# A change to a kernel

A Trainium2 kernel in Tile for eight cores. Each change is traced through the code before it is run; then its result is given, and at the end why.

## The inputs

From the reference program:

~~~python
D_MODEL = 1024
BATCH = 1
SEQ = 512
DEPTH = 2
N_A_LAYERS = DEPTH // 2
N_B_LAYERS = DEPTH - N_A_LAYERS
D_FF = 256 * ((8 * D_MODEL // 3 + 255) // 256)
CONV_WIDTH = 3
HEAD_DIM = 64
N_HEADS = D_MODEL // (2 * HEAD_DIM)
Q_BLOCK = 128
EPS = 1e-6
LAMBDA_STD = 0.1
kernel_name = "yoco_shortconv_diffattn_macaron"
_drawn_inputs = setup_float32
def setup_float32(seed: int = 0) -> dict:
    key = jax.random.key(0)
    ks = jax.random.split(key, 20)
    f32 = jnp.float32
    nrm = lambda k, shape, fan_in: jax.random.normal(k, shape, f32) * (fan_in ** -0.5)
    return {
        "x": jax.random.normal(ks[0], (BATCH, SEQ, D_MODEL), f32),
        "g_norm": 1.0 + 0.02 * jax.random.normal(ks[1], (DEPTH, 6, D_MODEL), f32),
        "w_ffn_gate": nrm(ks[2], (DEPTH, 2, D_MODEL, D_FF), D_MODEL),
        "w_ffn_up": nrm(ks[3], (DEPTH, 2, D_MODEL, D_FF), D_MODEL),
        "w_ffn_down": nrm(ks[4], (DEPTH, 2, D_FF, D_MODEL), D_FF),
        "w_conv_in": nrm(ks[5], (N_A_LAYERS, D_MODEL, 3 * D_MODEL), D_MODEL),
        "w_conv": nrm(ks[6], (N_A_LAYERS, CONV_WIDTH, D_MODEL), CONV_WIDTH),
        "w_conv_out": nrm(ks[7], (N_A_LAYERS, D_MODEL, D_MODEL), D_MODEL),
        "g_kv": 1.0 + 0.02 * jax.random.normal(ks[8], (D_MODEL,), f32),
        "w_kv": nrm(ks[9], (D_MODEL, 2 * D_MODEL), D_MODEL),
        "w_q": nrm(ks[10], (N_B_LAYERS, D_MODEL, D_MODEL), D_MODEL),
        "lambda_q1": LAMBDA_STD * jax.random.normal(ks[11], (N_B_LAYERS, HEAD_DIM), f32),
        "lambda_k1": LAMBDA_STD * jax.random.normal(ks[12], (N_B_LAYERS, HEAD_DIM), f32),
        "lambda_q2": LAMBDA_STD * jax.random.normal(ks[13], (N_B_LAYERS, HEAD_DIM), f32),
        "lambda_k2": LAMBDA_STD * jax.random.normal(ks[14], (N_B_LAYERS, HEAD_DIM), f32),
        "g_subln": 1.0 + 0.02 * jax.random.normal(ks[15], (N_B_LAYERS, 2 * HEAD_DIM), f32),
        "w_o": nrm(ks[16], (N_B_LAYERS, D_MODEL, D_MODEL), D_MODEL),
    }
def setup_float32(seed=0):
    import zlib
    import numpy as np
    out = dict(_drawn_inputs(seed))
    spreads = {}
    factors = {'g_kv': 3.571, 'lambda_k2': 2.741, 'g_subln': 5.225}
    for name, (base, spread) in spreads.items():
        noise = np.random.default_rng([zlib.crc32(name.encode()), seed]).standard_normal(out[name].shape)
        drawn = base * np.exp(spread * noise) if base else spread * noise
        out[name] = __import__('jax').numpy.asarray(drawn.astype(out[name].dtype))
    for name, factor in factors.items():
        out[name] = (out[name] * factor).astype(out[name].dtype)
    return out
def setup_inputs():
    return {k: jnp.asarray(v).astype(jnp.bfloat16) for k, v in setup_float32(0).items()}
~~~

## The kernel

This version passes the check below. Parts that the changes do not touch are left out, as marked.

~~~python
import math
import concourse.bass as bass
from concourse import masks, mybir
BF = mybir.dt.bfloat16
F32 = mybir.dt.float32
ACT = mybir.ActivationFunctionType
ALU = mybir.AluOpType
AX = mybir.AxisListType
NCORES = 8
S = 512
D = 1024
KB = D // 128
FFC = 352
FFP = 384
NCH = 4
CT = S // NCH
OT = CT // NCORES
EPS = 1e-6
LAMBDA_INIT = 0.8 - 0.6 * math.exp(-0.3 * 1)
NEG = -1e30
CORES = ("core_a", "core_b", "hbm")
def input_shard_spec():
    return {
        "w_ffn_gate": (None, None, None, CORES),
        "w_ffn_up": (None, None, None, CORES),
        "w_ffn_down": (None, None, CORES, None),
        "w_conv_out": (None, CORES, None),
        "w_q": (None, None, CORES),
        "w_o": (None, CORES, None),
        "w_conv": (None, None, CORES),
    }
AFTER = {"PE": 0.20, "DVE": 0.14, "ACT": 0.15, "POOL": 0.15, "SP": 0.0, "DMA": 0.4}
class Slot:
    def __init__(self, tag, make):
        self.tag, self.make, self.tile, self.users = tag, make, None, 0
    def __getitem__(self, key):
        return self.tile[key]
class Op:
    __slots__ = ("eng", "dur", "fn", "deps", "prio", "seq", "takes", "uses", "start", "end", "lag", "earliest", "sem")
class Plan:
    def __init__(self, capacity):
        self.ops, self.capacity = [], capacity
        self.writer, self.readers = {}, {}
    def op(self, eng, dur, fn, reads=(), writes=(), prio=0.0, after=(), lag=0.0):
        o = Op()
        o.eng, o.dur, o.fn, o.prio, o.seq = eng, dur, fn, prio, len(self.ops)
        o.lag, o.start, o.end, o.earliest = lag, None, None, 0.0
        deps = {id(d): d for d in after}
        o.takes, o.uses = [], []
        for v in (*reads, *writes):
            if isinstance(v, Slot) and v not in o.uses:
                o.uses.append(v)
                if not v.users:
                    o.takes.append(v)
                v.users += 1
        for v in reads:
            if v in self.writer:
                deps[id(self.writer[v])] = self.writer[v]
            self.readers.setdefault(v, []).append(o)
        for v in writes:
            if v in self.writer and self.writer[v] is not o:
                deps[id(self.writer[v])] = self.writer[v]
            for r in self.readers.pop(v, ()):
                if r is not o:
                    deps[id(r)] = r
            self.writer[v] = o
        o.deps = list(deps.values())
        self.ops.append(o)
        return o
    def schedule(self):
# ... lines 71 to 74 left out
        for o in self.ops:
            waits[o] = len(o.deps)
            for d in o.deps:
                users.setdefault(d, []).append(o)
# ... lines 79 to 83 left out
        while remaining:
            progress = False
            for eng, todo in cand.items():
# ... lines 87 to 117 left out
                for u in users.get(o, ()):
                    waits[u] -= 1
                    if not waits[u]:
                        t = u.earliest
                        for d in u.deps:
# ... lines 123 to 129 left out
            times += [t for todo in cand.values() for t, _ in todo if t > now + 1e-9]
            if not times:
                print([(o.seq,o.eng,o.prio,[v.tag for v in o.uses],[d.seq for d in o.deps if d.end is None]) for o in self.ops if o.end is None][:12])
                print(free, [(e, [(o.prio, [v.tag for v in o.takes]) for _, o in t]) for e, t in cand.items()])
            assert times, "the plan cannot run"
            now = min(times)
# ... lines 136 to 138 left out
        self.makespan = max(clock.values())
        return order
def kernel(tc, ins, outs):
    nc = tc.nc
    out = outs[0]
    groups = [list(range(NCORES))]
    x_in = ins["x"][0]
    CAP = {"gu": 4, "dn": 3, "st": 1, "part": 3, "hid": 3, "sg": 2, "gs": 2, "f": 3, "sq": 3, "r": 4, "h": 4,
           "hk": 3, "cs": 2, "z": 2, "bz": 2, "p": 2, "a": 2, "aT": 2, "sm": 4, "osq": 2, "ors": 2, "on": 2, "vT": 2,
           "junk": 2, "xn": 2, "ft": 2}
    plan = Plan(CAP)
    with (
        tc.sbuf_pool(name="const", bufs=1) as cp,
        tc.sbuf_pool(name="work", bufs=1) as wp,
        tc.psum_pool(name="ps", bufs=1) as pp,
    ):
        pid = nc.sync.partition_id()
        def slot(tag, shape, dt, name):
            pool = pp if tag in ("gu", "dn", "st") else wp
            return Slot(tag, lambda: pool.tile(shape, dt, name=name, tag=tag, bufs=CAP[tag]))
        def const(shape, dt, name):
            return cp.tile(shape, dt, name=name)
        def pe(n, cols=128):
            return n * max(cols / 1.95, 25.0) / 1000
        def act(n, sbuf=False, ptr=False):
            return ((n + (112 if sbuf else 61)) / 1.2 + (95 if ptr else 0)) / 1000
        def dve(n):
            return (n + 66) / 0.96 / 1000
        def pool_tt(n):
            return 0.18 + n * 1.8 / 1000
        nc.scalar.preload_act_table_set("natural_log_exp_and_others")
        epst = const([128, 1], F32, "epst")
        nc.vector.memset(epst[:], EPS)
        tiny = const([128, 1], F32, "tiny")
        nc.vector.memset(tiny[:], 2.0 ** -64)
        nl64 = const([128, 1], F32, "nl64")
        nc.vector.memset(nl64[:], -64.0 * math.log(2.0))
        ones_d = const([128, 128], BF, "ones_d")
        nc.vector.memset(ones_d[:], 1.0 / D)
        ones_v = const([128, 128], BF, "ones_v")
        nc.vector.memset(ones_v[:], 1.0 / 128)
        prow = const([128, 128], BF, "prow")
        nc.vector.memset(prow[:], 0.0)
        cu = const([128, 2 + S], F32, "cu")
        nc.vector.memset(cu[:, 0:2], 0.0)
        qp = [const([128, 2, CT], BF, f"qp{c}") for c in range(NCH)]
        for c in range(NCH):
            nc.vector.memset(qp[c][:], 0.0)
        wg, wu, wd = [], [], []
        for f in range(4):
            wg.append(const([128, KB, FFP], BF, f"wg{f}"))
            wu.append(const([128, KB, FFP], BF, f"wu{f}"))
            wd.append(const([128, 3, D], BF, f"wd{f}"))
        xt = [const([128, D], BF, f"xt{c}") for c in range(NCH)]
        xown = const([NCH * OT, D], BF, "xown")
        lam_in = const([128, 4, 64], BF, "lam_in")
        wci = const([128, KB, 3, 128], BF, "wci")
        wco = const([128, D], BF, "wco")
        wkv = const([128, KB, 2, 128], BF, "wkv")
        wq = const([128, KB, 128], BF, "wq")
        wo = const([128, D], BF, "wo")
        gcol = const([128, 128], F32, "gcol")
        lprod = const([128, 2, 64], F32, "lprod")
        lsum = const([128, 2], F32, "lsum")
        lexp = const([128, 2], F32, "lexp")
        nlam = const([128, 1], F32, "nlam")
        rs_buf = [[const([128, NCORES, KB * OT], BF, f"rs{p}_{c}") for c in range(NCH)] for p in range(2)]
        ag_buf = [[const([128, NCORES, KB * OT], BF, f"ag{p}_{c}") for c in range(NCH)] for p in range(2)]
        kv_buf = [const([128, NCORES, KB * OT], BF, f"kv_{c}") for c in range(NCH)]
        h0 = [const([128, KB, CT], BF, f"h0_{c}") for c in range(NCH)]
        xres = [const([128, KB, OT], F32, f"xres{c}") for c in range(NCH)]
        kT = const([128, S], BF, "kT")
        vv = const([128, NCH, 128], BF, "vv")
        ident = const([128, 128], BF, "ident")
        cmask = const([128, 128], BF, "cmask")
        masks.make_identity(nc, ident[:])
        nc.gpsimd.dma_start(out=prow[0:96, :], in_=ins["g_norm"].rearrange("l i (b f) -> (l i b) f", f=128))
        nc.gpsimd.dma_start(out=prow[96:104, :], in_=ins["g_kv"].rearrange("(b f) -> b f", f=128))
        nc.gpsimd.dma_start(out=prow[104:107, :], in_=ins["w_conv"][0])
        nc.gpsimd.dma_start(out=prow[107:108, :], in_=ins["g_subln"][:, :])
        masks.make_causal_mask(nc, cmask[:], mask_val=NEG)
        for f in range(4):
            nc.gpsimd.memset(wg[f][:, :, FFC:FFP], 0.0)
            nc.gpsimd.memset(wu[f][:, :, FFC:FFP], 0.0)
            nc.gpsimd.memset(wd[f][96:128, 2, :], 0.0)
        recent = []
        def load(key, us, dst, src, inflight):
            box = {}
            def issue():
                d = nc.sync.dma_start(out=dst, in_=src)
                box["ins"] = d.ins
                if len(recent) >= inflight and inflight:
                    tc.add_manual_dep(d.ins, recent[-inflight].name,
                                      mybir.DependencyInfo(mybir.DependencyClass.Sync, mybir.DependencyReason.DATA),
                                      reason="pace the weight loads")
                recent.append(d.ins)
            after = []
            if inflight and len(loads) >= inflight:
                after = [loads[-inflight]]
            o = plan.op("SP", 0.4, issue, after=after)
            d = plan.op("DMA", us, None, reads=(), writes=(key,), after=(o,), lag=0.9)
            d_start_lag[id(o)] = 0.65
            o.lag = 0.65
            loads.append(d)
        loads, d_start_lag = [], {}
        def load_gu(f, inflight):
            l, i = divmod(f, 2)
            for k in range(0, KB, 4):
                for w, src in ((wg, "w_ffn_gate"), (wu, "w_ffn_up")):
                    load(("w", src, f, k), 1.09, w[f][:, k:k + 4, 0:FFC],
                         ins[src][l, i, k * 128:(k + 4) * 128, :].rearrange("(k p) f -> p k f", p=128), inflight)
        def load_d(f, inflight):
            l, i = divmod(f, 2)
            load(("wd", f, 0), 1.59, wd[f][:, 0:2, :],
                 ins["w_ffn_down"][l, i, 0:256, :].rearrange("(k p) d -> p k d", p=128), inflight)
            load(("wd", f, 2), 0.6, wd[f][0:96, 2, :], ins["w_ffn_down"][l, i, 256:352, :], inflight)
        load(("xt", 0), 0.76, xt[0][:], x_in[0:CT, :], 0)
        load_gu(0, 0)
        for c in range(1, NCH):
            load(("xt", c), 0.76, xt[c][:], x_in[c * CT:(c + 1) * CT, :], 0)
        load_d(0, 0)
        for c in range(NCH):
            load(("xown", c), 0.1, xown[c * OT:(c + 1) * OT, :], x_in[bass.ds(pid * OT + c * CT, OT), :], 0)
        for j in (1, 2, 0):
            load(("wci", j), 1.46, wci[:, :, j, :],
                 ins["w_conv_in"][0].rearrange("(k p) n -> p k n", p=128)[:, :, bass.ds(pid * 128 + j * D, 128)], 3)
        load(("wco",), 0.76, wco[:], ins["w_conv_out"][0], 3)
        load_gu(1, 3)
        load_d(1, 3)
        load_gu(2, 3)
        load_d(2, 3)
        for j in range(2):
            load(("wkv", j), 1.46, wkv[:, :, j, :],
                 ins["w_kv"].rearrange("(k p) n -> p k n", p=128)[:, :, bass.ds(pid * 128 + j * D, 128)], 3)
        load(("wq",), 1.46, wq[:], ins["w_q"][0].rearrange("(k p) n -> p k n", p=128), 3)
        load(("wo",), 0.76, wo[:], ins["w_o"][0], 3)
        for j, n in enumerate(("lambda_q1", "lambda_k1", "lambda_q2", "lambda_k2")):
            load(("lam", j), 0.1, lam_in[:, j, :], ins[n][0].partition_broadcast(128), 3)
        load_gu(3, 3)
        load_d(3, 3)
        gps = slot("gu", [128, 128], BF, "gps")
        plan.op("PE", 0.1, lambda: nc.tensor.transpose(gps[:], prow[:], ident[:]), writes=(gps,)).earliest = 3.5
        def gcols():
            nc.vector.tensor_copy(gcol[:], gps[:])
            for i in (1, 5, 7, 11):
                nc.vector.tensor_scalar(out=gcol[:, i * 8:i * 8 + 8], in0=gcol[:, i * 8:i * 8 + 8],
                                        scalar1=0.5, scalar2=None, op0=ALU.mult)
            nc.vector.tensor_scalar(out=gcol[:, 107:108], in0=gcol[:, 107:108],
                                    scalar1=1.0 - LAMBDA_INIT, scalar2=None, op0=ALU.mult)
        plan.op("DVE", 0.9, gcols, reads=(gps,), writes=("gcol",))
        def gain(idx, n=OT):
            return gcol[:, idx * 8:idx * 8 + 8].unsqueeze(2).to_broadcast([128, KB, n])
        def emit_lambda(prio):
            lv = lam_in[:].rearrange("p (a b) f -> p a b f", a=2)
            def first():
                nc.vector.tensor_tensor(out=lprod[:], in0=lv[:, :, 0, :], in1=lv[:, :, 1, :], op=ALU.mult)
                nc.vector.tensor_reduce(out=lsum[:], in_=lprod[:], axis=AX.X, op=ALU.add)
            def last():
                nc.vector.tensor_tensor(out=nlam[:], in0=lexp[:, 1:2], in1=lexp[:, 0:1], op=ALU.subtract)
                nc.vector.tensor_scalar(out=nlam[:], in0=nlam[:], scalar1=-LAMBDA_INIT, scalar2=None, op0=ALU.add)
            plan.op("DVE", 0.5, first, reads=[("lam", j) for j in range(4)], writes=("lsum",), prio=prio)
            plan.op("ACT", 0.1, lambda: nc.scalar.activation(out=lexp[:], in_=lsum[:], func=ACT.Exp),
                    reads=("lsum",), writes=("lexp",), prio=prio)
            plan.op("DVE", 0.3, last, reads=("lexp",), writes=("nlam",), prio=prio)
# ... lines 303 to 305 left out
        with tc.collective(replica_groups=groups, shared_outs=shared, sems=n_sems) as cc:
            sem_iter = iter(cc.sems)
            def send(reads, key, dst, src, prio, **pattern):
                def issue():
                    sem = next(sem_iter)
                    inc = cc.remote_dma_broadcast_einops(dst, src(), remote_sem=sem, **pattern)
                    cc.wait_inc(sem, inc, acquire=[dst])
                o = plan.op("POOL", 0.08, issue, reads=reads, prio=prio, lag=0.2)
                plan.op("DMA", 0.73, None, reads=reads, writes=(key,), after=(o,), prio=prio)
            def prep(c, prio):
                junk = slot("junk", [128, D], BF, "junk")
                ss = slot("r", [128, OT], F32, "ss")
                xn = slot("xn", [128, D], BF, "xn")
                ps = slot("gu", [128, KB, CT], BF, "xtp")
                plan.op("ACT", 1.05, lambda: nc.scalar.activation(out=junk[:], in_=xt[c][:], func=ACT.Square,
                                                                  accum_out=ss[:, 0:1]),
                        reads=(("xt", c),), writes=(junk, ss), prio=prio)
                plan.op("ACT", 0.1, lambda: nc.scalar.activation(out=ss[:, 1:2], in_=ss[:, 0:1], func=ACT.Ln,
                                                                 scale=1.0 / D, bias=epst[:]), writes=(ss,), prio=prio)
                plan.op("ACT", 0.1, lambda: nc.scalar.activation(out=ss[:, 2:3], in_=ss[:, 1:2], func=ACT.Exp, scale=-0.5),
                        writes=(ss,), prio=prio)
                plan.op("DVE", 0.34, lambda: nc.vector.tensor_scalar(out=xn[:], in0=xt[c][:], scalar1=ss[:, 2:3],
                                                                     scalar2=None, op0=ALU.mult),
                        reads=(("xt", c), ss), writes=(xn,), prio=prio)
                def tr():
                    for k in range(KB):
                        nc.tensor.transpose(ps[:, k, :], xn[:, k * 128:(k + 1) * 128], ident[:])
                plan.op("PE", pe(8) * 1.5, tr, reads=(xn,), writes=(ps,), prio=prio)
                plan.op("DVE", dve(1024), lambda: nc.vector.tensor_tensor(out=h0[c][:], in0=ps[:], in1=gain(0, CT),
                                                                          op=ALU.mult),
                        reads=(ps, "gcol"), writes=(("ag", 0, c),), prio=prio)
            def prep_own(prio):
                ps = slot("gu", [128, KB, NCH * OT], BF, "xop")
                def tr():
                    for k in range(KB):
                        nc.tensor.transpose(ps[:, k, :], xown[:, k * 128:(k + 1) * 128], ident[:NCH * OT, :NCH * OT])
                plan.op("PE", pe(8, 64), tr, reads=[("xown", c) for c in range(NCH)], writes=(ps,), prio=prio)
                for c in range(NCH):
                    plan.op("DVE", dve(128), lambda c=c: nc.vector.tensor_copy(xres[c][:], ps[:, :, c * OT:(c + 1) * OT]),
                            reads=(ps,), writes=(("x", c),), prio=prio)
            def rhs_of(s, c, k):
                if s == 0:
                    return h0[c][:, k, :]
                return ag_buf[(s - 1) % 2][c][:, :, k * OT:(k + 1) * OT]
            def new_dn():
                return [slot("dn", [128, 4, CT], F32, f"dn{i}") for i in range(2)]
            def send_partial(s, c, dn, prio):
                part = slot("part", [128, NCORES, KB, OT], BF, "part")
                def evac(i):
                    pv = part[:].rearrange("p s m t -> p m s t")[:, 4 * i:4 * i + 4]
                    nc.scalar.copy(out=pv, in_=dn[i][:].rearrange("p m (s t) -> p m s t", s=NCORES))
                for i in range(2):
                    plan.op("ACT", act(512), lambda i=i: evac(i), reads=(dn[i],), writes=((part, i), part) if not i else ((part, i),),
                            prio=prio)
                send([(part, 0), (part, 1), part], ("rs", s, c), rs_buf[s % 2][c][:],
                     lambda: part[:].rearrange("p s m t -> p s (m t)"), prio, rearrange="R p S f -> S p R f")
            def out_proj(dn, i, w, rhs, nb):
                for m in range(4 * i, 4 * i + 4):
                    for b in range(nb):
                        nc.tensor.matmul(dn[i][:, m % 4, :], lhsT=w(b, m), rhs=rhs(b), start=b == 0, stop=b == nb - 1)
            def ffn(s, c, f, prio):
                hid = slot("hid", [128, 3, CT], BF, "hid")
                gate = slot("gu", [128, 3, CT], F32, "gate")
                up = slot("gu", [128, 3, CT], F32, "up")
                sg = slot("sg", [128, 3, CT], F32, "sg")
                gs = slot("gs", [128, 3, CT], F32, "gs")
                def mm(dst, w, b, ks):
                    for k in ks:
                        nc.tensor.matmul(dst[:, b, :], lhsT=w[:, k, b * 128:(b + 1) * 128], rhs=rhs_of(s, c, k),
                                         start=k == 0, stop=k == KB - 1)
                for dst, w, src in ((gate, wg[f], "w_ffn_gate"), (up, wu[f], "w_ffn_up")):
                    for b in range(3):
                        plan.op("PE", pe(8), lambda dst=dst, w=w, b=b: mm(dst, w, b, range(KB)),
                                reads=(("ag", s, c), ("w", src, f, 0), ("w", src, f, 4)),
                                writes=(dst, up), prio=prio)
                plan.op("ACT", act(384), lambda: nc.scalar.activation(out=sg[:], in_=gate[:], func=ACT.Exp, scale=-1.0),
                        reads=(gate,), writes=(sg,), prio=prio)
                plan.op("ACT", act(384, True, True), lambda: nc.scalar.activation(
                    out=sg[:], in_=sg[:], func=ACT.Ln, scale=2.0 ** -64, bias=tiny[:]), writes=(sg,), prio=prio)
                plan.op("ACT", act(384, True, True), lambda: nc.scalar.activation(
                    out=sg[:], in_=sg[:], func=ACT.Exp, scale=-1.0, bias=nl64[:]), writes=(sg,), prio=prio)
                plan.op("DVE", dve(384), lambda: nc.vector.tensor_tensor(out=gs[:], in0=gate[:], in1=sg[:], op=ALU.mult),
                        reads=(gate, sg), writes=(gs,), prio=prio)
                plan.op("DVE", dve(384), lambda: nc.vector.tensor_tensor(out=hid[:], in0=up[:], in1=gs[:], op=ALU.mult),
                        reads=(up, gs), writes=(hid,), prio=prio)
                dn = new_dn()
                for i in range(2):
                    plan.op("PE", pe(12), lambda i=i: out_proj(dn, i, lambda b, m: wd[f][:, b, m * 128:(m + 1) * 128],
                                                               lambda b: hid[:, b, :], 3),
                            reads=(hid, ("wd", f, 0), ("wd", f, 2)), writes=(dn[i],) if i else (dn[0], dn[1]), prio=prio)
                send_partial(s, c, dn, prio)
            def conv(s, c, prio):
# ... lines 398 to 401 left out
                bz = slot("bz", [128, CT], BF, "bz")
                def mm(dst, j):
                    for k in range(KB):
                        nc.tensor.matmul(dst(), lhsT=wci[:, k, j, :], rhs=rhs_of(s, c, k), start=k == 0, stop=k == KB - 1)
# ... lines 406 to 409 left out
                plan.op("DVE", dve(128), lambda: nc.vector.tensor_tensor(out=cu[:, 2 + o:2 + o + CT], in0=up[:], in1=cs[:],
                                                                         op=ALU.mult),
                        reads=(up, cs), writes=(("cu", c),), prio=prio)
                def tap(i):
                    src = cu[:, o + i:o + i + CT]
                    w = gcol[:, 104 + i:105 + i]
                    if i == 0:
                        nc.vector.tensor_scalar(out=z[:], in0=src, scalar1=w, scalar2=None, op0=ALU.mult)
                    else:
                        nc.vector.scalar_tensor_tensor(out=z[:], in0=src, scalar=w, in1=z[:], op0=ALU.mult, op1=ALU.add)
# ... lines 420 to 422 left out
                plan.op("DVE", dve(128), lambda: nc.vector.tensor_tensor(out=bz[:], in0=bc[:, 0, :], in1=z[:], op=ALU.mult),
                        reads=(bc, (bc, 0), z), writes=(bz,), prio=prio)
# ... lines 425 to 430 left out
            def kv(c, prio):
                ps = slot("gu", [128, 2, CT], F32, "kvp")
                vps = slot("gu", [128, CT], BF, "vps")
                vT = slot("vT", [128, CT], BF, "vT")
                def mm(j):
                    for k in range(KB):
                        nc.tensor.matmul(ps[:, j, :], lhsT=wkv[:, k, j, :], rhs=kv_buf[c][:, :, k * OT:(k + 1) * OT],
                                         start=k == 0, stop=k == KB - 1)
                plan.op("PE", pe(8), lambda: mm(1), reads=(("kvx", c), ("wkv", 1)), writes=(ps, vps), prio=prio)
                plan.op("PE", pe(8), lambda: mm(0), reads=(("kvx", c), ("wkv", 0)), writes=((ps, 0), ps), prio=prio)
                plan.op("DVE", dve(128), lambda: nc.vector.tensor_copy(vT[:], ps[:, 1, :]), reads=(ps,), writes=(vT,), prio=prio)
                plan.op("ACT", act(128), lambda: nc.scalar.copy(out=kT[:, c * CT:(c + 1) * CT], in_=ps[:, 0, :]),
                        reads=(ps, (ps, 0)), writes=(("k", c),), prio=prio)
                plan.op("PE", pe(1), lambda: nc.tensor.transpose(vps[:], vT[:], ident[:]), reads=(vT,), writes=(vps,), prio=prio)
                plan.op("DVE", dve(128), lambda: nc.vector.tensor_copy(vv[:, c, :], vps[:]), reads=(vps,), writes=(("v", c),),
                        prio=prio)
            def attn(s, c, prio):
                nk = (c + 1) * CT
                qps = slot("gu", [128, CT], F32, "qps")
                def mmq():
                    for k in range(KB):
                        nc.tensor.matmul(qps[:], lhsT=wq[:, k, :], rhs=rhs_of(s, c, k), start=k == 0, stop=k == KB - 1)
# ... lines 453 to 455 left out
                plan.op("DVE", dve(128), lambda: nc.vector.tensor_copy(qp[c][64:128, 1, :], qps[64:128, :]),
                        reads=(qps,), writes=(("q1", c),), prio=prio)
# ... lines 458 to 461 left out
                def scores(j):
                    if c:
                        nc.tensor.matmul(sc[j][:, 0:c * CT], lhsT=qp[c][:, j, :], rhs=kT[:, 0:c * CT], start=True, stop=True)
                    nc.tensor.matmul(sc[j][:, c * CT:nk], lhsT=qp[c][:, j, :], rhs=kT[:, c * CT:nk], start=True, stop=False)
                    nc.tensor.matmul(sc[j][:, c * CT:nk], lhsT=ident[:], rhs=cmask[:], start=False, stop=True)
# ... lines 467 to 470 left out
                    plan.op("DVE", dve(nk), lambda j=j: nc.vector.tensor_reduce(out=mx[:, j:j + 1], in_=sc[j][:, 0:nk],
                                                                                axis=AX.X, op=ALU.max),
                            reads=(sc[j],), writes=((mx, j), mx), prio=prio)
                    plan.op("DVE", dve(2), lambda j=j: nc.vector.tensor_scalar(
                        out=mx[:, 2 + j:3 + j], in0=mx[:, j:j + 1], scalar1=-0.125, scalar2=None, op0=ALU.mult),
                        reads=((mx, j),), writes=((mx, 2 + j), mx), prio=prio)
# ... lines 477 to 480 left out
                def norm():
                    nc.vector.reciprocal(mx[:, 6:8], mx[:, 4:6])
                    nc.vector.tensor_tensor(out=mx[:, 7:8], in0=mx[:, 7:8], in1=nlam[:], op=ALU.mult)
                plan.op("DVE", 0.3, norm, reads=("nlam", (mx, 4), (mx, 5)), writes=((mx, 6), mx), prio=prio)
                plan.op("DVE", (nk / 4 + 120) / 960, lambda: nc.vector.tensor_scalar(
                    out=p[:, 0, 0:nk], in0=p[:, 0, 0:nk], scalar1=mx[:, 6:7], scalar2=None, op0=ALU.mult),
                    reads=((mx, 6), mx), writes=((p, 0), p), prio=prio)
                plan.op("DVE", dve(nk) + 0.06, lambda: nc.vector.scalar_tensor_tensor(
                    out=a[:, 0:nk], in0=p[:, 1, 0:nk], scalar=mx[:, 7:8], in1=p[:, 0, 0:nk], op0=ALU.mult, op1=ALU.add),
                    reads=((mx, 6), mx, (p, 0), (p, 1), p), writes=(a,), prio=prio)
                aps = slot("gu", [128, NCH, CT], BF, "aps")
                ops = slot("gu", [128, CT], F32, "ops")
                aT = slot("aT", [128, NCH, CT], BF, "aT")
                def tr():
                    for kb in range(c + 1):
                        nc.tensor.transpose(aps[:, kb, :], a[:, kb * CT:(kb + 1) * CT], ident[:])
# ... lines 497 to 499 left out
                def av():
                    for kb in range(c + 1):
                        nc.tensor.matmul(ops[:], lhsT=vv[:, kb, :], rhs=aT[:, kb, :], start=kb == 0, stop=kb == c)
# ... lines 503 to 507 left out
                plan.op("ACT", act(128), lambda: nc.scalar.activation(out=osq[:], in_=ops[:], func=ACT.Square),
                        reads=(ops,), writes=(osq,), prio=prio)
                plan.op("PE", pe(1), lambda: nc.tensor.matmul(oms[:], lhsT=ones_v[:], rhs=osq[:], start=True, stop=True),
                        reads=(osq,), writes=(oms,), prio=prio)
                plan.op("ACT", act(128, False, True), lambda: nc.scalar.activation(out=ors[:], in_=oms[:], func=ACT.Ln,
                                                                                   bias=epst[:]),
                        reads=(oms,), writes=(ors,), prio=prio)
                plan.op("ACT", act(128, True), lambda: nc.scalar.activation(out=ors[:], in_=ors[:], func=ACT.Exp, scale=-0.5),
                        writes=(ors,), prio=prio)
                plan.op("DVE", dve(128) + 0.06, lambda: nc.vector.scalar_tensor_tensor(
                    out=on[:], in0=ops[:], scalar=gcol[:, 107:108], in1=ors[:], op0=ALU.mult, op1=ALU.mult),
                    reads=(ops, ors), writes=(on,), prio=prio)
                dn = new_dn()
                for i in range(2):
                    plan.op("PE", pe(4), lambda i=i: out_proj(dn, i, lambda b, m: wo[:, m * 128:(m + 1) * 128],
                                                              lambda b: on[:], 1),
                            reads=(on, ("wo",)), writes=(dn[i],) if i else (dn[0], dn[1]), prio=prio)
                send_partial(s, c, dn, prio)
            def stat(src, dep, prio):
                sq = slot("sq", [128, KB, OT], BF, "sq")
                ps = slot("st", [128, OT], F32, "stp")
                r = slot("r", [128, OT], F32, "r")
                plan.op("ACT", act(128, True), lambda: nc.scalar.activation(out=sq[:], in_=src()[:], func=ACT.Square),
                        reads=(dep,), writes=(sq,), prio=prio)
                def mm():
                    for k in range(KB):
                        nc.tensor.matmul(ps[:], lhsT=ones_d[:], rhs=sq[:, k, :], start=k == 0, stop=k == KB - 1)
                plan.op("PE", pe(8, 16), mm, reads=(sq,), writes=(ps,), prio=prio)
                plan.op("ACT", act(16, False, True), lambda: nc.scalar.activation(out=r[:], in_=ps[:], func=ACT.Ln, bias=epst[:]),
                        reads=(ps,), writes=(r,), prio=prio)
                plan.op("ACT", act(16, True), lambda: nc.scalar.activation(out=r[:], in_=r[:], func=ACT.Exp, scale=-0.5),
                        writes=(r,), prio=prio)
                return r
            def over_blocks(r):
                return r[:].unsqueeze(1).to_broadcast([128, KB, OT])
            POST = {0: 1, 1: 3, 2: 5, 3: 7, 4: 9, 5: 11}
            NEXT = {0: 2, 1: 4, 2: 6, 3: 8, 4: 10}
            def post(s, c, prio):
                rbuf = rs_buf[s % 2][c]
                f = slot("f", [128, KB, OT], F32, "f")
                fg = slot("f", [128, KB, OT], F32, "fg")
                plan.op("DVE", dve(1024), lambda: nc.vector.tensor_reduce(
                    out=f[:].rearrange("p m t -> p (m t)"), in_=rbuf[:].rearrange("p r f -> p f r"), axis=AX.X, op=ALU.add),
                    reads=(("rs", s, c),), writes=(f, fg), prio=prio)
                plan.op("POOL", pool_tt(128), lambda: nc.gpsimd.tensor_tensor(out=fg[:], in0=f[:], in1=gain(POST[s]), op=ALU.mult),
                        reads=(f, "gcol"), writes=(fg,), prio=prio)
                rf = stat(lambda: f, f, prio)
                plan.op("DVE", dve(128), lambda: nc.vector.tensor_tensor(out=fg[:], in0=fg[:], in1=over_blocks(rf), op=ALU.mult),
                        reads=(rf,), writes=(fg,), prio=prio)
                if s == 5:
# ... lines 558 to 560 left out
                    plan.op("DVE", dve(128), lambda: nc.vector.tensor_tensor(out=xb[:], in0=xres[c][:], in1=fg[:], op=ALU.add),
                            reads=(fg, ("x", c)), writes=(xb,), prio=prio)
                    def tr():
                        for k in range(KB):
                            nc.tensor.transpose(ps[:, k, :], xb[:, k, :], ident[:])
                    plan.op("PE", pe(8), tr, reads=(xb,), writes=(ps,), prio=prio)
                    plan.op("DVE", dve(1024), lambda: nc.vector.tensor_copy(ft[:], ps[:].rearrange("t k p -> t (k p)")),
                            reads=(ps,), writes=(ft,), prio=prio)
# ... lines 569 to 572 left out
                plan.op("DVE", dve(128), lambda: nc.vector.tensor_tensor(out=xres[c][:], in0=xres[c][:], in1=fg[:], op=ALU.add),
                        reads=(fg,), writes=(("x", c),), prio=prio)
# ... lines 575 to 580 left out
                plan.op("DVE", dve(128), lambda: nc.vector.tensor_tensor(out=h[:], in0=xg[:], in1=over_blocks(rx), op=ALU.mult),
                        reads=(xg, rx), writes=(h,), prio=prio)
# ... lines 583 to 600 left out
            for s in range(6):
                for c in range(NCH):
                    n = float(NCH * s + c)
                    if s == 1:
                        conv(s, c, n)
                    elif s == 4:
                        if c == 0:
                            emit_lambda(n)
                        attn(s, c, n)
                    else:
                        ffn(s, c, {0: 0, 2: 1, 3: 2, 5: 3}[s], n)
                    post(s, c, n)
            order = plan.schedule()
            print("plan makespan", plan.makespan)
            with tc.manual_schedule():
                for o in order:
                    for v in o.takes:
                        v.tile = v.make()
                    if o.fn is not None:
                        o.fn()
~~~

## The check

Each version is built for the chip and then run in the instruction-level simulator with its race detector on. The run must end, and the outputs must be finite and agree with the reference within bounds. A version can fail by a data race, a semaphore race, a deadlock, NaN or inf, wrong values, a read of memory that it has not written, or a refusal by the build. The simulator fills memory that was never written with NaN and refuses most reads of bytes that still belong to an earlier tile. Tile gives a tile its slot at its first write; tiles of one tag take their slots in the order in which the code first writes them, while other ready work may be reordered; a deadlock over slots is found when the kernel is built.

## Change 1, to the kernel above

~~~diff
--- before.py
+++ after.py
@@ -36,7 +36,7 @@
     def __getitem__(self, key):
         return self.tile[key]
 class Op:
-    __slots__ = ("eng", "dur", "fn", "deps", "prio", "seq", "takes", "uses", "start", "end", "lag", "earliest", "sem")
+    __slots__ = ("eng", "dur", "fn", "deps", "prio", "seq", "takes", "uses", "start", "end", "lag", "earliest", "ret")
 class Plan:
     def __init__(self, capacity):
         self.ops, self.capacity = [], capacity
@@ -44,7 +44,7 @@
     def op(self, eng, dur, fn, reads=(), writes=(), prio=0.0, after=(), lag=0.0):
         o = Op()
         o.eng, o.dur, o.fn, o.prio, o.seq = eng, dur, fn, prio, len(self.ops)
-        o.lag, o.start, o.end, o.earliest = lag, None, None, 0.0
+        o.lag, o.start, o.end, o.earliest, o.ret = lag, None, None, 0.0, None
         deps = {id(d): d for d in after}
         o.takes, o.uses = [], []
         for v in (*reads, *writes):
@@ -143,7 +143,7 @@
     out = outs[0]
     groups = [list(range(NCORES))]
     x_in = ins["x"][0]
-    CAP = {"gu": 4, "dn": 3, "st": 1, "part": 3, "hid": 3, "sg": 2, "gs": 2, "f": 3, "sq": 3, "r": 4, "h": 4,
+    CAP = {"gu": 4, "dn": 3, "st": 1, "part": 3, "hid": 3, "sg": 2, "gs": 2, "f": 3, "sq": 3, "sr": 3, "r": 4, "h": 4,
            "hk": 3, "cs": 2, "z": 2, "bz": 2, "p": 2, "a": 2, "aT": 2, "sm": 4, "osq": 2, "ors": 2, "on": 2, "vT": 2,
            "junk": 2, "xn": 2, "ft": 2}
     plan = Plan(CAP)
@@ -166,7 +166,6 @@
             return (n + 66) / 0.96 / 1000
         def pool_tt(n):
             return 0.18 + n * 1.8 / 1000
-        nc.scalar.preload_act_table_set("natural_log_exp_and_others")
         epst = const([128, 1], F32, "epst")
         nc.vector.memset(epst[:], EPS)
         tiny = const([128, 1], F32, "tiny")
@@ -178,7 +177,9 @@
         ones_v = const([128, 128], BF, "ones_v")
         nc.vector.memset(ones_v[:], 1.0 / 128)
         prow = const([128, 128], BF, "prow")
-        nc.vector.memset(prow[:], 0.0)
+        nc.vector.memset(prow[96:128, :], 0.0)
+        nc.scalar.dma_start(out=prow[0:96, :], in_=ins["g_norm"].rearrange("l i (b f) -> (l i b) f", f=128))
+        nc.scalar.preload_act_table_set("natural_log_exp_and_others")
         cu = const([128, 2 + S], F32, "cu")
         nc.vector.memset(cu[:, 0:2], 0.0)
         qp = [const([128, 2, CT], BF, f"qp{c}") for c in range(NCH)]
@@ -212,72 +213,76 @@
         ident = const([128, 128], BF, "ident")
         cmask = const([128, 128], BF, "cmask")
         masks.make_identity(nc, ident[:])
-        nc.gpsimd.dma_start(out=prow[0:96, :], in_=ins["g_norm"].rearrange("l i (b f) -> (l i b) f", f=128))
-        nc.gpsimd.dma_start(out=prow[96:104, :], in_=ins["g_kv"].rearrange("(b f) -> b f", f=128))
-        nc.gpsimd.dma_start(out=prow[104:107, :], in_=ins["w_conv"][0])
-        nc.gpsimd.dma_start(out=prow[107:108, :], in_=ins["g_subln"][:, :])
+        nc.scalar.dma_start(out=prow[96:104, :], in_=ins["g_kv"].rearrange("(b f) -> b f", f=128))
+        nc.scalar.dma_start(out=prow[104:107, :], in_=ins["w_conv"][0])
+        nc.scalar.dma_start(out=prow[107:108, :], in_=ins["g_subln"][:, :])
         masks.make_causal_mask(nc, cmask[:], mask_val=NEG)
         for f in range(4):
             nc.gpsimd.memset(wg[f][:, :, FFC:FFP], 0.0)
             nc.gpsimd.memset(wu[f][:, :, FFC:FFP], 0.0)
             nc.gpsimd.memset(wd[f][96:128, 2, :], 0.0)
-        recent = []
-        def load(key, us, dst, src, inflight):
-            box = {}
+        def load(key, us, dst, src, gate=None):
             def issue():
                 d = nc.sync.dma_start(out=dst, in_=src)
-                box["ins"] = d.ins
-                if len(recent) >= inflight and inflight:
-                    tc.add_manual_dep(d.ins, recent[-inflight].name,
+                if gate is not None:
+                    tc.add_manual_dep(d.ins, gate.ret.ins.name,
                                       mybir.DependencyInfo(mybir.DependencyClass.Sync, mybir.DependencyReason.DATA),
                                       reason="pace the weight loads")
-                recent.append(d.ins)
-            after = []
-            if inflight and len(loads) >= inflight:
-                after = [loads[-inflight]]
-            o = plan.op("SP", 0.4, issue, after=after)
-            d = plan.op("DMA", us, None, reads=(), writes=(key,), after=(o,), lag=0.9)
-            d_start_lag[id(o)] = 0.65
-            o.lag = 0.65
-            loads.append(d)
-        loads, d_start_lag = [], {}
-        def load_gu(f, inflight):
+            o = plan.op("SP", 0.4, issue, after=(gate,) if gate else (), lag=0.65)
+            plan.op("DMA", us, None, writes=(key,), after=(o,), lag=0.9)
+        def load_gu(f, k, which, gate=None):
             l, i = divmod(f, 2)
-            for k in range(0, KB, 4):
-                for w, src in ((wg, "w_ffn_gate"), (wu, "w_ffn_up")):
-                    load(("w", src, f, k), 1.09, w[f][:, k:k + 4, 0:FFC],
-                         ins[src][l, i, k * 128:(k + 4) * 128, :].rearrange("(k p) f -> p k f", p=128), inflight)
-        def load_d(f, inflight):
+            w, src = ((wg, "w_ffn_gate"), (wu, "w_ffn_up"))[which]
+            load(("w", src, f, k), 1.09, w[f][:, k:k + 4, 0:FFC],
+                 ins[src][l, i, k * 128:(k + 4) * 128, :].rearrange("(k p) f -> p k f", p=128), gate)
+        def load_d(f, j, gate=None):
             l, i = divmod(f, 2)
-            load(("wd", f, 0), 1.59, wd[f][:, 0:2, :],
-                 ins["w_ffn_down"][l, i, 0:256, :].rearrange("(k p) d -> p k d", p=128), inflight)
-            load(("wd", f, 2), 0.6, wd[f][0:96, 2, :], ins["w_ffn_down"][l, i, 256:352, :], inflight)
-        load(("xt", 0), 0.76, xt[0][:], x_in[0:CT, :], 0)
-        load_gu(0, 0)
-        for c in range(1, NCH):
-            load(("xt", c), 0.76, xt[c][:], x_in[c * CT:(c + 1) * CT, :], 0)
+            if not j:
+                load(("wd", f, 0), 1.59, wd[f][:, 0:2, :],
+                     ins["w_ffn_down"][l, i, 0:256, :].rearrange("(k p) d -> p k d", p=128), gate)
+            else:
+                load(("wd", f, 2), 0.6, wd[f][0:96, 2, :], ins["w_ffn_down"][l, i, 256:352, :], gate)
+        def load_x(c):
+            load(("xt", c), 0.76, xt[c][:], x_in[c * CT:(c + 1) * CT, :])
+        def load_cols(key, dst, name, j, gate):
+            w = ins[name][0] if len(ins[name].shape) == 3 else ins[name]
+            load(key, 1.46, dst, w.rearrange("(k p) n -> p k n", p=128)[:, :, bass.ds(pid * 128 + j * D, 128)], gate)
+        load_x(0)
+        for k in (0, 4):
+            for which in range(2):
+                load_gu(0, k, which)
+        load_x(1)
         load_d(0, 0)
+        load_d(0, 1)
+        load_x(2)
+        load_x(3)
         for c in range(NCH):
-            load(("xown", c), 0.1, xown[c * OT:(c + 1) * OT, :], x_in[bass.ds(pid * OT + c * CT, OT), :], 0)
-        for j in (1, 2, 0):
-            load(("wci", j), 1.46, wci[:, :, j, :],
-                 ins["w_conv_in"][0].rearrange("(k p) n -> p k n", p=128)[:, :, bass.ds(pid * 128 + j * D, 128)], 3)
-        load(("wco",), 0.76, wco[:], ins["w_conv_out"][0], 3)
-        load_gu(1, 3)
-        load_d(1, 3)
-        load_gu(2, 3)
-        load_d(2, 3)
-        for j in range(2):
-            load(("wkv", j), 1.46, wkv[:, :, j, :],
-                 ins["w_kv"].rearrange("(k p) n -> p k n", p=128)[:, :, bass.ds(pid * 128 + j * D, 128)], 3)
-        load(("wq",), 1.46, wq[:], ins["w_q"][0].rearrange("(k p) n -> p k n", p=128), 3)
-        load(("wo",), 0.76, wo[:], ins["w_o"][0], 3)
-        for j, n in enumerate(("lambda_q1", "lambda_k1", "lambda_q2", "lambda_k2")):
-            load(("lam", j), 0.1, lam_in[:, j, :], ins[n][0].partition_broadcast(128), 3)
-        load_gu(3, 3)
-        load_d(3, 3)
+            load(("xown", c), 0.1, xown[c * OT:(c + 1) * OT, :], x_in[bass.ds(pid * OT + c * CT, OT), :])
+        LATER = {
+            0: [lambda g: load_cols(("wci", 1), wci[:, :, 1, :], "w_conv_in", 1, g),
+                lambda g: load_cols(("wci", 2), wci[:, :, 2, :], "w_conv_in", 2, g)],
+            1: [lambda g: load_cols(("wci", 0), wci[:, :, 0, :], "w_conv_in", 0, g),
+                lambda g: load(("wco",), 0.76, wco[:], ins["w_conv_out"][0], g)],
+            2: [lambda g: load_gu(1, 0, 0, g), lambda g: load_gu(1, 4, 0, g)],
+            3: [lambda g: load_gu(1, 0, 1, g), lambda g: load_gu(1, 4, 1, g)],
+            4: [lambda g: load_d(1, 0, g)],
+            5: [lambda g: load_d(1, 1, g)],
+            6: [lambda g: load_gu(2, 0, 0, g)],
+            7: [lambda g: load_gu(2, 4, 0, g)],
+            8: [lambda g: load_gu(2, 0, 1, g), lambda g: load_gu(2, 4, 1, g)],
+            9: [lambda g: load_d(2, 0, g), lambda g: load_d(2, 1, g)],
+            10: [lambda g: load_cols(("wkv", 1), wkv[:, :, 1, :], "w_kv", 1, g),
+                 lambda g: load_cols(("wkv", 0), wkv[:, :, 0, :], "w_kv", 0, g)],
+            11: [lambda g: load(("wq",), 1.46, wq[:], ins["w_q"][0].rearrange("(k p) n -> p k n", p=128), g)],
+            12: [lambda g: load(("wo",), 0.76, wo[:], ins["w_o"][0], g)] + [
+                lambda g, j=j, n=n: load(("lam", j), 0.1, lam_in[:, j, :], ins[n][0].partition_broadcast(128), g)
+                for j, n in enumerate(("lambda_q1", "lambda_k1", "lambda_q2", "lambda_k2"))],
+            13: [lambda g: load_gu(3, 0, 0, g), lambda g: load_gu(3, 4, 0, g)],
+            14: [lambda g: load_gu(3, 0, 1, g), lambda g: load_gu(3, 4, 1, g)],
+            15: [lambda g: load_d(3, 0, g), lambda g: load_d(3, 1, g)],
+        }
         gps = slot("gu", [128, 128], BF, "gps")
-        plan.op("PE", 0.1, lambda: nc.tensor.transpose(gps[:], prow[:], ident[:]), writes=(gps,)).earliest = 3.5
+        plan.op("PE", 0.1, lambda: nc.tensor.transpose(gps[:], prow[:], ident[:]), writes=(gps,)).earliest = 2.5
         def gcols():
             nc.vector.tensor_copy(gcol[:], gps[:])
             for i in (1, 5, 7, 11):
@@ -331,9 +336,11 @@
                     for k in range(KB):
                         nc.tensor.transpose(ps[:, k, :], xn[:, k * 128:(k + 1) * 128], ident[:])
                 plan.op("PE", pe(8) * 1.5, tr, reads=(xn,), writes=(ps,), prio=prio)
-                plan.op("DVE", dve(1024), lambda: nc.vector.tensor_tensor(out=h0[c][:], in0=ps[:], in1=gain(0, CT),
-                                                                          op=ALU.mult),
-                        reads=(ps, "gcol"), writes=(("ag", 0, c),), prio=prio)
+                for k in (0, 4):
+                    plan.op("DVE", dve(512), lambda k=k: nc.vector.tensor_tensor(
+                        out=h0[c][:, k:k + 4, :], in0=ps[:, k:k + 4, :],
+                        in1=gcol[:, k:k + 4].unsqueeze(2).to_broadcast([128, 4, CT]), op=ALU.mult),
+                        reads=(ps, "gcol"), writes=(("ag", 0, c, k),), prio=prio)
             def prep_own(prio):
                 ps = slot("gu", [128, KB, NCH * OT], BF, "xop")
                 def tr():
@@ -353,12 +360,14 @@
                 part = slot("part", [128, NCORES, KB, OT], BF, "part")
                 def evac(i):
                     pv = part[:].rearrange("p s m t -> p m s t")[:, 4 * i:4 * i + 4]
-                    nc.scalar.copy(out=pv, in_=dn[i][:].rearrange("p m (s t) -> p m s t", s=NCORES))
+                    return nc.scalar.copy(out=pv, in_=dn[i][:].rearrange("p m (s t) -> p m s t", s=NCORES))
                 for i in range(2):
-                    plan.op("ACT", act(512), lambda i=i: evac(i), reads=(dn[i],), writes=((part, i), part) if not i else ((part, i),),
+                    last = plan.op("ACT", act(512), lambda i=i: evac(i), reads=(dn[i],), writes=((part, i), part) if not i else ((part, i),),
                             prio=prio)
                 send([(part, 0), (part, 1), part], ("rs", s, c), rs_buf[s % 2][c][:],
                      lambda: part[:].rearrange("p s m t -> p s (m t)"), prio, rearrange="R p S f -> S p R f")
+                for ld in LATER.get(NCH * s + c, ()):
+                    ld(last)
             def out_proj(dn, i, w, rhs, nb):
                 for m in range(4 * i, 4 * i + 4):
                     for b in range(nb):
@@ -372,8 +381,12 @@
                 def mm(dst, w, b, ks):
                     for k in ks:
                         nc.tensor.matmul(dst[:, b, :], lhsT=w[:, k, b * 128:(b + 1) * 128], rhs=rhs_of(s, c, k),
-                                         start=k == 0, stop=k == KB - 1)
-                for dst, w, src in ((gate, wg[f], "w_ffn_gate"), (up, wu[f], "w_ffn_up")):
+                                         start=k == 0 and (s > 0 or b == 0), stop=k == KB - 1 and (s > 0 or b == 2))
+                for k in (0, 4) if not s else ():
+                    for dst, w, src in ((gate, wg[f], "w_ffn_gate"), (up, wu[f], "w_ffn_up")):
+                        plan.op("PE", pe(12), lambda dst=dst, w=w, k=k: [mm(dst, w, b, range(k, k + 4)) for b in range(3)],
+                                reads=(("ag", s, c, k), ("w", src, f, k)), writes=(dst, up), prio=prio)
+                for dst, w, src in ((gate, wg[f], "w_ffn_gate"), (up, wu[f], "w_ffn_up")) if s else ():
                     for b in range(3):
                         plan.op("PE", pe(8), lambda dst=dst, w=w, b=b: mm(dst, w, b, range(KB)),
                                 reads=(("ag", s, c), ("w", src, f, 0), ("w", src, f, 4)),
@@ -524,15 +537,19 @@
                             reads=(on, ("wo",)), writes=(dn[i],) if i else (dn[0], dn[1]), prio=prio)
                 send_partial(s, c, dn, prio)
             def stat(src, dep, prio):
-                sq = slot("sq", [128, KB, OT], BF, "sq")
+                sq = slot("sq", [128, OT, KB], F32, "sq")
+                sr = slot("sr", [128, OT], BF, "sr")
                 ps = slot("st", [128, OT], F32, "stp")
                 r = slot("r", [128, OT], F32, "r")
-                plan.op("ACT", act(128, True), lambda: nc.scalar.activation(out=sq[:], in_=src()[:], func=ACT.Square),
-                        reads=(dep,), writes=(sq,), prio=prio)
-                def mm():
-                    for k in range(KB):
-                        nc.tensor.matmul(ps[:], lhsT=ones_d[:], rhs=sq[:, k, :], start=k == 0, stop=k == KB - 1)
-                plan.op("PE", pe(8, 16), mm, reads=(sq,), writes=(ps,), prio=prio)
+                plan.op("ACT", act(128, True), lambda: nc.scalar.activation(
+                    out=sq[:].rearrange("p t m -> p m t"), in_=src()[:], func=ACT.Square),
+                    reads=(dep,), writes=(sq,), prio=prio)
+                def fold():
+                    with nc.allow_low_precision("rounded once per partition, averaged over 128"):
+                        nc.vector.tensor_reduce(out=sr[:], in_=sq[:], axis=AX.X, op=ALU.add)
+                plan.op("DVE", dve(128), fold, reads=(sq,), writes=(sr,), prio=prio)
+                plan.op("PE", 0.03, lambda: nc.tensor.matmul(ps[:], lhsT=ones_d[:], rhs=sr[:], start=True, stop=True),
+                        reads=(sr,), writes=(ps,), prio=prio)
                 plan.op("ACT", act(16, False, True), lambda: nc.scalar.activation(out=r[:], in_=ps[:], func=ACT.Ln, bias=epst[:]),
                         reads=(ps,), writes=(r,), prio=prio)
                 plan.op("ACT", act(16, True), lambda: nc.scalar.activation(out=r[:], in_=r[:], func=ACT.Exp, scale=-0.5),
@@ -617,4 +634,4 @@
                     for v in o.takes:
                         v.tile = v.make()
                     if o.fn is not None:
-                        o.fn()
+                        o.ret = o.fn()
~~~

### Trace

1. The hunks in order.
 - `Op`: field `sem` goes, `ret` comes and starts as None.
 - `CAP`: new tag `sr`, 3 slots.
 - Table preload moves below the first `prow` DMA.
 - `prow`: the memset covers only rows 96:128. Four gain DMAs move from the gpsimd queue to the scalar queue.
 - `load` takes a gate op; `load_gu` and `load_d` are split; `load_x` and `load_cols` are new; `LATER` maps 0..15 to loads.
 - `gps` gets `earliest` 2.5.
 - `prep`: the h0 multiply is split into halves, keys `("ag", 0, c, 0)` and `("ag", 0, c, 4)`.
 - `send_partial`: `evac` returns its instruction and `LATER` loads are planned there.
 - `ffn`: for s = 0 the order is k half, then gate/up, then b, with new start/stop flags.
 - `stat`: `sq` is F32 [128, 16, 8], a Vector fold into bf16 `sr`, one matmul.
 - Emission: `o.ret = o.fn()`.

2. `sem` and `ret`. No printed line uses `o.sem`, and the old constructor never set it. Part of `schedule` is left out, so a use there cannot be excluded. `ret` is declared in the slots and assigned.

3. `prow`. Is any row read by `nc.tensor.transpose(gps[:], prow[:], ident[:])` unwritten? Rows 0..95 come from g_norm (2·6·8 = 96 rows) and rows 96..127 from the memset. Rows 96:104, 104:107 and 107:108 are then overwritten by DMAs emitted after the memset, and Tile tracks that overlap. The memset starts at quadrant boundary 96 with 32 partitions. The DMAs are bf16 to bf16 with no cast, accumulate or transpose, so the scalar queue can issue them: the Trainium skill's DMA page keeps casts and accumulation for GpSimd. All 128 rows are covered.

4. Table preload. It now follows one DMA issue on the scalar queue and still precedes every activation, all of which are emitted later. The order of DMA and preload carries no data.

5. Gate of a load. `gate.ret.ins.name` needs the gate emitted first. The SP op has `after=(gate,)`, so it follows the gate in the plan. The gate is `last`, the i = 1 evac; its lambda returns `evac(i)`, which returns `nc.scalar.copy(...)`. `ret` is therefore set when `issue` runs. Could SP stall for ever? A gated DMA waits on an ACT copy emitted before it, and each wait points backward in one emitted order that respects the plan's dependencies, so these edges make no cycle.

6. Removed pacing. `recent` and `loads` go together with the manual dependency between loads. Each weight has its own constant tile, so no buffer was protected by that pacing.

7. Who writes each weight before its first reader is planned? `op` makes a read edge only if `v in self.writer`, so a load planned after its reader would leave the reader free to be emitted first. `send_partial(s, c)` runs `LATER[4*s + c]`.
 - wci 1, 2 at 0; wci 0 and wco at 1: conv begins at 4.
 - gate/up of f = 1 at 2 and 3, down at 4 and 5: ffn s = 2 begins at 8.
 - f = 2 at 6..9: s = 3 begins at 12.
 - wq at 11, wo and the four lambdas at 12: attention and `emit_lambda` begin at 16.
 - f = 3 at 13..15: s = 5 begins at 20.
 The numbers 4 and 5 occur only if conv calls `send_partial`; its end is left out, though its output must be sent in the same way.

8. `wkv` is planned at 10. `kv(c)` reads `("wkv", 1)` and `("wkv", 0)`. The printed main loop does not call `kv`, so the call sits in left-out lines. If it ran for c = 0 at s = 2, it would be planned at 8, before the writer, and could read unwritten `wkv`. If it runs at s = 3 (12 and later), both halves are known. The original load order put `wkv` after all of f = 2, which suits use during s = 3, but this is not proof. The place stays open.

9. `load_cols`. `w_conv_in` has rank 3 and is indexed by 0; `w_kv` has rank 2 and is used whole. The column slice `bass.ds(pid*128 + j*D, 128)` is the removed one. The destinations match: j = 0..2 for wci, 0..1 for wkv. The loop variables `j` and `n` of the lambda loads are bound as defaults.

10. The h0 halves. k = 0 writes blocks 0..3 with gain columns 0..3; k = 4 writes 4..7 with columns 4..7. Together they are the old `gain(0, CT)`. The old key `("ag", 0, c)` has no writer now; with s = 0 the matmuls read the new keys, and conv works at s = 1.

11. PSUM flags for s = 0. `gate` is 3·128·4 = 1536 bytes, inside one 2 KiB bank. Does one start serve three columns groups? Trip one: b = 0, k = 0 starts, clearing the bank's bits and writing columns 0..127. b = 0, k = 1..3 adds. b = 1, k = 0 has start False, meets clear bits on columns 128..255 and overwrites; k = 1..3 adds. b = 2 does the same. In the second half k = 4..7 adds for every b, with no new start. The last trip is b = 2, k = 7, with stop. The Trainium skill's PSUM page gives exactly this idiom: first flag only on the first matmul in the bank, disjoint columns. An old start per b with this interleaving would have been safe too only with all of K per b; the changed flags fit the new order. `up` has its own bank. For s > 0 both conditions reduce to k == 0 and k == 7.

12. Can the halves be reordered against each other? Every one writes `up` in the plan, so gate 0, up 0, gate 4, up 4 are chained. TensorE matmuls complete in program order. The exponential reads `gate` after gate 4.

13. `gu` slots. The first gate op takes both `gate` and `up`, as the six-op form did, so the 4-slot accounting keeps `up` reserved before its first write. The half split does not add a tile.

14. `stat`. `sq` holds [t, m]; the activation writes it through a [p, m, t] view, shape [128, 8, 16], equal to `src`. The reduce along X sums m, giving [128, 16]. `ones_d` holds 1/1024, and the matmul sums 128 partitions, so the total is the mean over 1024. Rounding each partition's sum to bf16 gives about 2^-9 relative error, averaged over 128 terms. The bf16 output is inside `allow_low_precision`. The matmul takes bf16 on both sides; output is 64 bytes in the `st` bank, start and stop both True.

15. Tags `sq` and `sr`. `sq` is read by the fold only, `sr` by the matmul only; each is released by its reader. Growth is 3·256 + 3·32 = 864 bytes, small; PSUM stays at 4 + 3 + 1 = 8 banks.

16. Weighing. The printed additions all close: coverage of `prow`, flags, shapes, gates. The one exposed place is step 8, where an unseen call decides between a good order and a read of unwritten `wkv`. The riskiest printed access is the shared-bank accumulation, closed by `start=k == 0 and (s > 0 or b == 0)`. The forecast is a pass, with an unwritten read as the main alternative.

Verdict before the run: it passes the check (chance of passing: 69 in 100).

### Result

The version passed the check.

## Why change 1 passed

A near version read memory that it had not written, or went out of bounds:

~~~text
concourse.bass_interp.WorkerFailure: Worker process crashed during simulation: 1 (exit code 1), 2 (exit code 1), 3 (exit code 1), 4 (exit code 1), 5 (exit code 1), 6 (exit code 1), 7 (exit code 1), 8 (exit code 1)
Worker 1 raised ValueError: xown_145: access pattern [[16384, 4], [1, 16384]] at element offset 0, with 2-byte elements, spans bytes [0, 32768) of each partition, counted from the tensor's first byte there, but the tensor's bytes there are [0, 2048). On trn2 a run past the end does not wrap into the next partition: it lands on whatever is allocated after the tensor in the same one. Keep the access inside the tensor, or allocate one tensor that covers the whole range
[cut]
~~~

From that version to this one:

~~~diff
--- before.py
+++ after.py
@@ -256,7 +256,7 @@
         load_d(0, 1)
         load_x(2)
-        load(("xown",), 0.2, xown[:].rearrange("(c t) d -> c t d", c=NCH),
-             x_in.rearrange("(c q) d -> c q d", c=NCH)[:, bass.ds(pid * OT, OT), :])
         load_x(3)
+        for c in range(NCH):
+            load(("xown", c), 0.1, xown[c * OT:(c + 1) * OT, :], x_in[bass.ds(pid * OT + c * CT, OT), :])
         LATER = {
             0: [lambda g: load_cols(("wci", 1), wci[:, :, 1, :], "w_conv_in", 1, g),
@@ -347,5 +347,5 @@
                     for k in range(KB):
                         nc.tensor.transpose(ps[:, k, :], xown[:, k * 128:(k + 1) * 128], ident[:NCH * OT, :NCH * OT])
-                plan.op("PE", pe(8, 64), tr, reads=(("xown",),), writes=(ps,), prio=prio)
+                plan.op("PE", pe(8, 64), tr, reads=[("xown", c) for c in range(NCH)], writes=(ps,), prio=prio)
                 for c in range(NCH):
                     plan.op("DVE", dve(128), lambda c=c: nc.vector.tensor_copy(xres[c][:], ps[:, :, c * OT:(c + 1) * OT]),
~~~

The near version failed on one load. It viewed the constant tile as `xown[:].rearrange("(c t) d -> c t d", c=NCH)`, a destination whose first dimension is the 4 chunks and whose next dimension steps one whole partition, 16 times. The message gives `[[16384, 4], [1, 16384]]`: 16 rows of 1024 elements read as one run of 16384, so 32768 bytes in a partition where the tensor has 2048. The deciding rule stands in the message and in the Trainium skill's SBUF and DMA pages: partitions come from dim 0 alone, and a later run continues inside the same partition.

This version keeps `for c in range(NCH)` with `xown[c * OT:(c + 1) * OT, :]`. Each destination has 16 partitions in dim 0 and 1024 elements, 2048 bytes, so nothing leaves the row. The four keys `("xown", c)` are all read by the transpose op.

The other place that could break is the first ffn's shared bank: `start=k == 0 and (s > 0 or b == 0)` clears the bank's bits once. With a start per `b`, the first half would finish a block's four matmuls and the next block's start would then clear that block's bits, so in the later half the k = 4 matmuls of b = 0 and b = 1 would overwrite their partial sums; only b = 2 would still add.

On a chip. No chip run of this version is shown, and a pass in the simulator leaves that open.

The trace in hindsight. The forecast was right; steps 5, 7, 11 and 14 carry it. Step 11 is loosely worded but true in "An old start per b with this interleaving would have been safe too only with all of K per b": interleaving splits K, so the b = 1 start would clear b = 0's bits and k = 4 would overwrite its partial sum. Step 7's "numbers 4 and 5 occur only if conv calls `send_partial`" rested on left-out lines, and it omits 6 and 7, which also fall in conv and load the gate weights of f = 2. Step 8 left open whether `kv` is planned after `wkv`; the pass makes a read before that write unlikely, without showing the call. Step 2's doubt about `sem` in `schedule` is settled for this run. The trace never tested the `xown` loads, whose slices this version keeps.

To carry over. When a load into an SBUF tile is merged into one DMA, check that its view keeps partitions in dim 0 only; when K is split across interleaved groups in one PSUM bank, count which matmuls start.
